# A change to a kernel

A Trainium2 kernel in raw Bass. Each change is traced through the code before it is run; then its result is given, and at the end why.

## The inputs

From the reference program:

~~~python
D_MODEL = 1024
BATCH = 1
SEQ = 512
DEPTH = 1
NSA_HEADS = 8
NSA_KV_GROUPS = 2
NSA_HEAD_DIM = 64
CMP_BLOCK = 32
CMP_STRIDE = 16
CMP_HIDDEN = 128
SEL_BLOCK = 64
SEL_TOPK = 8
WINDOW = 512
Q_BLOCK = 128
GLA_HEADS = 4
GLA_DK = 64
GLA_DV = 128
GLA_CHUNK = 64
GLA_LOWRANK = 16
GLA_TAU = 16.0
D_FF = 2816
EPS = 1e-6
NEG_INF = -1e30
FORCE = 1e9
NSA_Q_W = NSA_HEADS * NSA_HEAD_DIM
NSA_KV_W = NSA_KV_GROUPS * NSA_HEAD_DIM
GLA_K_W = GLA_HEADS * GLA_DK
GLA_V_W = GLA_HEADS * GLA_DV
D_MIX = NSA_Q_W + GLA_V_W
IN_SPLITS = (NSA_Q_W, NSA_KV_W, NSA_KV_W, NSA_KV_W, NSA_KV_W, NSA_KV_W, NSA_KV_W, NSA_HEADS * 3, GLA_K_W, GLA_K_W, GLA_V_W, GLA_V_W, GLA_LOWRANK)
D_IN_PROJ = sum(IN_SPLITS)
D_POOL = D_MODEL
POOL_GROUPS = 4
POOL_GROUP_DIM = D_POOL // POOL_GROUPS
POOL_WINDOWS = (2, 4, 8, 16)
D_MLSTM = D_MODEL
MLSTM_HEADS = 4
HEAD_DIM = D_MLSTM // MLSTM_HEADS
N_DIRS = 2
CONV_WIDTH = 5
CHUNK = 128
N_BRANCHES = 2
NEG_INIT = -1e30
_drawn_inputs = setup_inputs
def setup_inputs(seed=0):
    out = dict(first_inputs(seed))
    for name, value in second_inputs(seed + 1).items():
        if name != "x":
            out[name + "_2"] = value
    return out
def setup_inputs(seed=0):
    import zlib
    import numpy as np
    out = dict(_drawn_inputs(seed))
    spreads = {}
    factors = {'ffn1_norm': 3.915,
     'nsa_pe_k': 64.0,
     'nsa_pe_v': 32.961,
     'gla_norm': 21.793,
     'ffn2_norm': 5.996,
     'conv_qk_b_2': 8.0,
     'b_igate_2': 51.494,
     'nsa_w1_k': 5.354,
     'nsa_w2_k': 5.082}
    for name, (base, spread) in spreads.items():
        noise = np.random.default_rng([zlib.crc32(name.encode()), seed]).standard_normal(out[name].shape)
        drawn = base * np.exp(spread * noise) if base else spread * noise
        out[name] = __import__('jax').numpy.asarray(drawn.astype(out[name].dtype))
    for name, factor in factors.items():
        out[name] = (out[name] * factor).astype(out[name].dtype)
    return out
~~~

## The kernel

This version passes the check below. Parts that the changes do not touch are left out, as marked.

~~~python
from contextlib import ExitStack
import concourse.bass as bass
import numpy as np
from concourse import mybir
F32 = mybir.dt.float32
F32R = mybir.dt.float32r
I32 = mybir.dt.int32
ALU = mybir.AluOpType
ACT = mybir.ActivationFunctionType
AX = mybir.AxisListType
P = 128
T = 512
D = 1024
DC = D // P
TT = T // P
FF = 2816
FT = FF // P
EPS = 1e-6
NEG = -1e30
NH, NG, DH = 8, 2, 64
HPG = NH // NG
CMP_BLOCK, CMP_STRIDE, CMP_HID = 32, 16, 128
NCMP = (T - CMP_BLOCK) // CMP_STRIDE + 1
NC32 = NCMP + 1
GH, GDK, GDV, GC = 4, 64, 128, 64
LOWR = 16
MH, MD, MC = 4, 256, 128
NCH = T // MC
VW = MD + 1
Y_FREE = 2
POOL_W = (2, 4, 8, 16)
CONV = 5
MT_KC, MT_VC, MT_GATE, MT_GK, MT_GQ, MT_Q, MT_VS, MT_VW, MT_KS, MT_KW, MT_GR, MT_GV = (
    0, 1, 2, 3, 5, 7, 11, 12, 13, 14, 15, 19)
MTILES = 23
# ... lines 36 to 42 stand in the diff
HALF_BANK, ADD_BANK = 5, 7
O_AT = 2 * P
GO_BANKS = (6, 7, 5, 6)
LIN_SLOTS = 3
GO_SLOT = 15
GV_BANKS = (5, 7, 6, 4)
FFN_UNITS = 2 * FT + FT
U_FFN1 = 0
U_PROJ = U_FFN1 + FFN_UNITS
U_MIXOUT = U_PROJ + MTILES
U_FFN2 = U_MIXOUT + DC
V_UNITS = DC // 2
U_VALUES = (U_FFN2 + FFN_UNITS, U_FFN2 + FFN_UNITS + V_UNITS + 1)
U_GATES = U_VALUES[0] + V_UNITS
HEAD_UNITS = 8
U_HEADS = U_VALUES[1] + V_UNITS
U_GB = U_HEADS + MH * HEAD_UNITS
U_PB = U_GB + DC
U_POOL = U_PB + DC
U_MIX2 = U_POOL + 2 * DC
U_PA = U_MIX2 + 2
U_OUT = U_PA + 2 * DC
NUNITS = U_OUT + DC
CONSTS = {}
_at = 0
for _name, _width in (("ident", P), ("ones", P), ("eps", 1), ("one", 1), ("dist", T), ("keep", T),
# ... lines 69 to 85 left out
        self.engine, self.sem, self.n, self.offset = engine, sem, 0, 0
# ... lines 87 to 95 left out
def build(nc, dram, out):
    with ExitStack() as ctx:
        def sb(name, shape, dt=F32, scope=ctx):
            return scope.enter_context(nc.sbuf_tensor(name, shape, dt))
        def sem(name):
            return ctx.enter_context(nc.semaphore(name))
# ... lines 102 to 105 left out
        w_raw = sb("w_raw", [P, 2, D])
        w_hi = sb("w_hi", [P, 2, D], F32R)
        w_lo = sb("w_lo", [P, 2, D], F32R)
# ... lines 109 to 204 left out
        pooling.close()
        m_hi = sb("m_hi", [P, DC, T], F32R, second)
        m_lo = sb("m_lo", [P, DC, T], F32R, second)
        g_row = sb("g_row", [P, D], F32, second)
        second.close()
        dup = scr[:, 0:4, :]
        rows = scr[:, 4:8, :].rearrange("p a t -> p (a t)")[:, 0:2 * 16 * NG * NCMP].rearrange(
            "p (s l g n) -> p s l g n", s=2, l=16, g=NG)
        c_score = scr[:, 0:2, :].rearrange("p a t -> p (a t)").rearrange(
            "p (q h n) -> p q h n", q=TT, h=NH)
        prob = scr[:, 0:2 * RING, :]
        def turned(m, g):
            return third_t[:, g, :] if m % 3 == 2 else prob_t[:, 2 * (m % 3) + g, :]
        def tile_(t):
            return proj[:, kept(t), :]
        kst_tok = proj[:, 0:2, :].rearrange("p a t -> p (a t)").rearrange("p (q d) -> p q d", q=TT)
        k_in, q_in = proj[:, kept(MT_GK):kept(MT_GK) + 2, :], proj[:, kept(MT_GQ):kept(MT_GQ) + 2, :]
        o_tok = proj[:, kept(MT_GV):kept(MT_GV) + GH, :]
        square_junk = scr[:, 2 * RING, :]
        gated_v = proj[:, kept(MT_GR):kept(MT_GR) + GH, :]
        rows_of = [d_mat[:, 0, :], d_mat[:, 1, :], h_sum[:, 0, :], h_sum[:, 1, :]] + [
            q_sc[:, k // 2, k % 2, :] for k in range(4)]
        yb = scr[:, 0:2, :]
        a_tok, wk_tok, floor_tok = (scr[:, 6 + k // 2, k % 2 * 256:k % 2 * 256 + 256].rearrange("p (c r) -> p c r", c=NCH)
                                    for k in range(3))
# ... lines 230 to 236 stand in the diff
        tok_ready, tok_done = sem("tok_ready"), sem("tok_done")
        gate_done = sem("gate_done")
        rows_done = sem("rows_done")
        cmp_pe = sem("cmp_pe")
        gel_done = sem("gel_done")
        kvc_done = sem("kvc_done")
        cexp_ready, cexp_done, cprob_done = sem("cexp_ready"), sem("cexp_done"), sem("cprob_done")
        pct_done = [sem("pct_done_even"), sem("pct_done_odd")]
        bias_done = sem("bias_done")
        score_ready, neg_done, exp_done = sem("score_ready"), sem("neg_done"), sem("exp_done")
        prob_done, turn_ready, prob_t_done = sem("prob_done"), sem("turn_ready"), sem("prob_t_done")
        pv_done, oc_done = sem("pv_done"), sem("oc_done")
        o_hi_done, o_lo_done = sem("o_hi_done"), sem("o_lo_done")
        z_ready, gln_done, b_done, eb_done = sem("z_ready"), sem("gln_done"), sem("b_done"), sem("eb_done")
        kst_diff, kst_exp, kst_done = sem("kst_diff"), sem("kst_exp"), sem("kst_done")
        kst_turned, gv_turned = sem("kst_turned"), sem("gv_turned")
        kst_copied, gv_copied = sem("kst_copied"), sem("gv_copied")
        a_ready, a_done, a_used, i_used = sem("a_ready"), sem("a_done"), sem("a_used"), sem("i_used")
        add_ready, state_done = sem("add_ready"), sem("state_done")
        gsq_done, mean_sq = sem("gsq_done"), sem("mean_sq")
        root_bits, root_step = sem("root_bits"), sem("root_step")
        o_copied, go_scaled = sem("o_copied"), sem("go_scaled")
        rl_done = sem("rl_done")
        go_turned, go_done, go_hi, go_lo = sem("go_turned"), sem("go_done"), sem("go_hi"), sem("go_lo")
        raw_full = [sem("raw_full0"), sem("raw_full1")]
        w_hi_done, w_lo_done = sem("w_hi_done"), sem("w_lo_done")
        unit_done = sem("unit_done")
        small_in = sem("small_in")
        x_in = [sem(f"x_in{c}") for c in range(DC // 2)]
# ... lines 266 to 341 left out
        def stream(c):
            return hn_lo_done, c + 1
        def raw(n):
            return lambda c: (raw_lo_done, DC * n + c + 1)
        STREAM_BANKS = (5, 7)
        OPENING_BANKS = (4, 6, 0, 1, 2, 3, 0, 1)
        NM_BANKS, IN_BANKS = (7, 3), (4, 5)
        SQUARE_BANKS = {1: 1, 2: 2, 3: 3, 4: 7, 5: 0}
        def square_of(n, c):
            return ps[:, SQUARE_BANKS[c], :] if n == 0 and c in SQUARE_BANKS else scr[:, c, :]
        def head_bank(j, core):
            return j % 2 if core else OPENING_BANKS[j]
        def values_of(c, p):
            return v_aug[:, c, bass.ds(p * VW, VW)]
        def values_out_of(tt, half):
            return v_aug[:, tt, 2 * half * VW:(2 * half + 2) * VW].rearrange("p (h d) -> p h d", h=2)[:, :, 0:MD]
        def project_bank(u):
            return 2 + (u if u < 4 else u % 2)
        block = ctx.enter_context(nc.Block())
        def unit(c, per=0, i=0):
            assert per % 2 == 0
            return c + per * i, c // 2 + per // 2 * i, c % 2
        @block.sync
        def _(sp):
            def stream(c):
                sp.dma_start(x[:, c:c + 2, :], dram["x"][c * P:(c + 2) * P, :].rearrange("(a p) t -> p a t", p=P)
# ... lines 368 to 375 stand in the diff
            stream(6)
            for u in range(2, 4):
                sp.wait_ge(w_lo_done, u - 1)
                sp.dma_start(w_raw[:, u % 2, :], dram["units"][u]).then_inc(raw_full[u % 2], 16)
            sp.dma_start(const[:, FIRST_CONST:], dram["const"][:, FIRST_CONST:]).then_inc(rest_in, 16)
            with sp.Fori(2, (NUNITS + 1) // 2) as i:
                for slot in range(2):
                    sp.wait_ge(w_lo_done, 2 * i + slot - 1)
                    sp.dma_start(w_raw[:, slot, :],
                                 dram["units"][bass.ds(2 * i + slot, 1)].rearrange("u p n -> p (u n)")
                                 ).then_inc(raw_full[slot], 16)
            for n, (tt, half) in enumerate(PIECES):
                if n in POOL_ADDS:
                    sp.wait_ge(x_out_pool, POOL_ADDS.index(n) + 1)
                else:
                    sp.wait_ge(x_out, DVE_ADDS.index(n) + 1)
                sp.dma_start(out[tt * P:(tt + 1) * P, half * T:(half + 1) * T], scr[:, n, :]).then_inc(out_sem, 16)
            sp.wait_ge(out_sem, 16 * len(PIECES))
        @block.gpsimd
        def _(pool):
            def tail(u, slot):
                pool.wait_ge(w_hi_done, u + 1)
                nc.gpsimd.tensor_tensor(w_lo[:, slot, :], w_raw[:, slot, :], w_hi[:, slot, :].bitcast(F32),
                                        ALU.subtract).then_inc(w_lo_done, 1)
            def tails(first, end):
                if first % 2:
                    tail(first, 1)
                    first += 1
                with pool.Fori(first // 2, end // 2) as i:
                    for slot in range(2):
# ... lines 406 to 413 stand in the diff
            tails(U_FFN1 + 4, U_MIXOUT + 2)
            v, t, y = c_sum[:, 16:32], c_max[:, 16:32], g_col[:, :]
            pool.wait_ge(gsq_done, GH * TT)
            nc.gpsimd.tensor_scalar(v, y, 1.0 / GDV, EPS, ALU.mult, ALU.add).then_inc(mean_sq, 1)
            pool.wait_ge(root_bits, 1)
            nc.gpsimd.tensor_scalar(y, y, 2.0 ** -65 / 1.48, None, ALU.mult).then_inc(root_step, 1)
            for n in range(3):
                pool.wait_ge(root_step, 4 * n + 1)
                nc.gpsimd.tensor_tensor(t, y, v, ALU.mult).then_inc(root_step, 1)
                pool.wait_ge(root_step, 4 * n + 2)
                nc.gpsimd.tensor_tensor(t, t, y, ALU.mult).then_inc(root_step, 1)
                pool.wait_ge(root_step, 4 * n + 3)
                nc.gpsimd.tensor_scalar(t, t, -0.5, 1.5, ALU.mult, ALU.add).then_inc(root_step, 1)
                pool.wait_ge(root_step, 4 * n + 4)
                nc.gpsimd.tensor_tensor(y, y, t, ALU.mult).then_inc(root_step, 1)
            pool.wait_ge(root_step, 13)
            for tt in range(TT):
                own = o_tok[:, tt, :].rearrange("p (h d) -> p h d", h=GH)
                pool.wait_ge(o_copied, tt + 1)
                nc.gpsimd.tensor_tensor(own, own, g_col[:, tt * GH:(tt + 1) * GH].unsqueeze(2).to_broadcast([P, GH, GDV]), ALU.mult
                                        ).then_inc(go_scaled, 1)
            tails(U_MIXOUT + 2, U_FFN2 + 1)
            pool.wait_ge(w_lo_done, U_FFN2 + 2)
            tails(U_FFN2 + 2, NUNITS)
            for n in POOL_ADDS:
                pool.wait_ge(sum_done, n + 1)
                nc.gpsimd.tensor_tensor(sum_piece(n), sum_piece(n), x_piece(n), ALU.add).then_inc(x_out_pool, 1)
        @block.tensor
        def _(pe):
            def tile_unit(un, bank, hi, lo, chunks=None, first=0, amid=None, amid_at=1, home=None):
                u, _, slot = un
                pe.wait_ge(w_lo_done, u + 1)
                for n in range(DC):
                    k = (first + n) % DC
                    if chunks is not None:
                        pe.wait_ge(*chunks(k))
                    if amid is not None and n == amid_at:
                        amid()
                    at = slice(k * P, (k + 1) * P)
                    whi, wlo = (w_hi[:, slot, at], w_lo[:, slot, at]) if home is None else (home[0][:, at], home[1][:, at])
                    nc.tensor.matmul(ps[:, bank, :], whi, hi[:, k, :], start=(n == 0), stop=False)
                    nc.tensor.matmul(ps[:, bank, :], whi, lo[:, k, :], start=False, stop=False)
                    mm = nc.tensor.matmul(ps[:, bank, :], wlo, hi[:, k, :], start=False, stop=(n == DC - 1))
                mm.then_inc(unit_done, 1)
            def first_pair():
                pe.wait_ge(warm_set, 1)
                for n in range(WARM):
                    nc.tensor.matmul(ps[:, 6, :], warm.to_broadcast([P, P]), warm.to_broadcast([P, T]), start=True, stop=True)
                def high(u, k, stop=False):
                    pe.wait_ge(raw_hi_done, k + 1)
                    nc.tensor.matmul(ps[:, 4 + u, :], w_hi[:, u, k * P:(k + 1) * P], h_hi[:, k, :], start=(k == 0), stop=False)
                def rest(u, k, stop=False):
                    pe.wait_ge(raw_lo_done, k + 1)
                    return nc.tensor.matmul(ps[:, 4 + u, :], w_hi[:, u, k * P:(k + 1) * P], h_lo[:, k, :], start=False, stop=stop)
# ... lines 468 to 478 stand in the diff
                for k in range(3):
                    low(0, k)
                rest(0, 2)
                rest(1, 2)
                for k in range(3, 6):
                    high(0, k)
                    high(1, k)
                    low(0, k)
                pe.wait_ge(w_lo_done, 2)
                low(1, 0)
                rest(0, 3)
                rest(1, 3)
                for k in (6, 7):
                    high(0, k)
                    high(1, k)
                    low(0, k)
                    rest(0, k - 2)
                    rest(1, k - 2)
                for k in (1, 2):
                    low(1, k)
                rest(0, 6)
                rest(1, 6)
                low(1, 3)
                rest(0, 7, True).then_inc(unit_done, 1)
                rest(1, 7)
# ... lines 504 to 529 left out
            def ffn(u0, n, norm_of):
                def pair(i, first=False):
                    for f in range(2):
                        pe.wait_ge(hid_done, FT * n + 2 * i + f + 1)
                        for m in range(2):
# ... lines 535 to 538 left out
                            elif first and norm_of == 0 and m == 0:
# ... lines 540 to 546 left out
                            elif first and (f, m) == (1, 0):
# ... lines 548 to 551 left out
                def down(un, kp, half, start=False, stop=False):
                    u, _, slot = un
                    pe.wait_ge(w_lo_done, u + 1)
# ... lines 555 to 560 left out
                    for kk, dd in order:
                        at, (mv_hi, mv_lo) = (kk * 4 + dd) * P, moving[kk]
                        acc = ps[:, half * 4 + dd, :]
                        nc.tensor.matmul(acc, w_hi[:, slot, at:at + P], mv_hi, start=start and kk == 0, stop=False)
                        nc.tensor.matmul(acc, w_hi[:, slot, at:at + P], mv_lo, start=False, stop=False)
                        mm = nc.tensor.matmul(acc, w_lo[:, slot, at:at + P], mv_hi, start=False,
# ... lines 567 to 586 left out
            def project():
                for u in range(MTILES):
# ... lines 589 to 593 left out
                    elif u == 2:
                        row_of_roots(1)
                    elif u == 3:
                        decay_arguments()
                    elif u == 4:
                        turn_gates()
                    elif u == 7:
                        compress()
                    elif u == 9:
                        turn_compressed_hidden()
                    elif u == 10:
                        compressed_heads()
                    elif u == 11:
                        turn_state_keys()
                    elif u == 12:
                        compressed_scores()
                    elif u == 13:
                        turn_values()
                    elif u == 17:
                        turn_compressed()
                    elif u == 20:
# ... lines 615 to 618 left out
                    elif u == 21:
# ... lines 620 to 703 left out
            def attention():
# ... lines 705 to 788 left out
                for n in range(NBATCH):
# ... lines 790 to 804 left out
                    elif beside and step == 2:
# ... lines 806 to 831 left out
            def head_values(half):
                for n in range(V_UNITS):
                    u, _, slot = unit(U_VALUES[half] + n)
                    pe.wait_ge(w_lo_done, u + 1)
                    for kk in range(2):
# ... lines 837 to 839 left out
                        for tt in range(TT):
# ... lines 841 to 846 left out
                            nc.tensor.matmul(acc, h_hi[:, k, tok], w_hi[:, slot, at], start=(k == 0), stop=False)
                            nc.tensor.matmul(acc, h_lo[:, k, tok], w_hi[:, slot, at], start=False, stop=False)
                            mm = nc.tensor.matmul(acc, h_hi[:, k, tok], w_lo[:, slot, at], start=False, stop=(k == DC - 1))
# ... lines 850 to 863 left out
            def mlstm(h, units=True, core=True):
                p = h - 1
                def project(j):
                    if units:
# ... lines 868 to 870 left out
                        elif not core and j == 2:
                            pe.wait_ge(values_out, 2 * TT)
                        tile_unit(unit(U_HEADS + j, HEAD_UNITS, h), head_bank(j, core), n_hi, n_lo,
                                  stream if not core and j == 0 else None)
                    for i in () if units else GATE_B_AT[j]:
# ... lines 876 to 939 left out
                if core and units:
# ... lines 941 to 956 left out
            def pooled():
# ... lines 958 to 974 left out
                for n in range(2):
                    u, _, slot = unit(U_MIX2 + n)
                    pe.wait_ge(w_lo_done, u + 1)
                    if n:
                        pe.wait_ge(ev_done, EV_POOL + 2 * DC + 2)
                    for g in range(2):
                        for dt in range(2):
                            for ck in range(2):
# ... lines 983 to 986 left out
                                whi, wlo = w_hi[:, slot, at:at + P], w_lo[:, slot, at:at + P]
# ... lines 988 to 992 left out
            def output():
                steps = [(k, tt) for k in range(DC - 2) for tt in range(TT)] + [(DC - 2, 0), (DC - 2, 1)]
                pieces = [(k, tt, half, part) for k, tt in steps for half in range(2) for part in ("high", "low")]
                pieces += [(DC - 1, 0, half, part) for part in ("high", "low") for half in range(2)]
                pieces += [(DC - 1, 1, half, part) for half in range(2) for part in ("high", "low")]
                pieces += [(k, 2, half, part) for k in (DC - 2, DC - 1) for half in range(2) for part in ("high", "low")]
                pieces += [(k, TT - 1, half, part) for half in range(2) for k in (DC - 2, DC - 1) for part in ("high", "low")]
                for k, tt, half, part in pieces:
                    u, _, slot = unit(U_OUT + k)
                    if tt == 0 and half == 0:
                        if part == "high":
                            pe.wait_ge(w_hi_done, u + 1)
                            pe.wait_ge(m_lo_done, k + 1)
                        else:
                            pe.wait_ge(w_lo_done, u + 1)
                    if part == "high" and k == 0 and tt >= 2 and half == 0:
# ... lines 1009 to 1011 left out
                    if part == "high":
                        nc.tensor.matmul(acc, m_hi[:, k, tok], w_hi[:, slot, at], start=(k == 0), stop=False)
                        nc.tensor.matmul(acc, m_lo[:, k, tok], w_hi[:, slot, at], start=False, stop=False)
                        continue
                    mm = nc.tensor.matmul(acc, m_hi[:, k, tok], w_lo[:, slot, at], start=False, stop=(k == DC - 1))
                    if k == DC - 1 and (half == 1 or tt == TT - 1):
                        mm.then_inc(out_done, 1)
                    elif k < DC - 2 and tt == TT - 1 and half == 1:
# ... lines 1020 to 1025 left out
            ffn(U_FFN2, 1, 2)
            head_values(0)
            gates()
            head_values(1)
            mlstm(0, core=False)
            pe.wait_ge(tokrow_done, 1)
            with pe.Fori(1, MH) as h:
                mlstm(h)
            mlstm(MH, units=False)
            merge_b()
            pooled()
            merge_a()
            output()
        @block.scalar
        def _(act):
            def head(un):
                u, turn, slot = un
                act.wait_ge(raw_full[slot], 16 * (turn + 1))
                act.wait_ge(unit_done, u - 1)
                nc.scalar.activation(w_hi[:, slot, :], w_raw[:, slot, :], ACT.Copy).then_inc(w_hi_done, 1)
            def load_root():
                nc.scalar.activation(spare[:, :], c_("one"), ACT.Sqrt)
            def load_exponential():
                nc.scalar.activation(spare[:, :], c_("one"), ACT.Exp)
            def squares(n, lo, hi):
                for c in range(lo, hi):
# ... lines 1052 to 1064 stand in the diff
                nc.scalar.activation(r_col[:, :], ps[:, 0, 0:TT], ACT.Sqrt, scale=1.0 / D, bias=c_("eps")).then_inc(rms_done, 1)
            def root_row(n):
                act.wait_ge(spread_done, n + 1)
                nc.scalar.activation(r_row[:, :], ps[:, 6 if n == 3 else 1, :], ACT.Copy).then_inc(r_row_done, 1)
            def root_of_both():
                act.wait_ge(ssq_done, 4)
                nc.scalar.activation(x_col[:, :], ps[:, 5, 0:TT], ACT.Sqrt, scale=1.0 / D, bias=c_("eps")).then_inc(rms_done, 1)
                act.wait_ge(mean_done, 1)
                nc.scalar.activation(r_col[:, :], g_col[:, 0:TT], ACT.Sqrt, scale=1.0 / D, bias=c_("eps")).then_inc(rms_done, 1)
            def stream_head(c):
                act.wait_ge(hn_done, c + 1)
                nc.scalar.activation(n_hi[:, c, :], ps[:, STREAM_BANKS[c % 2], :], ACT.Copy).then_inc(hn_hi_done, 1)
            def ffn(u0, n, norm_of, gain):
                def pair(i, first=False):
                    for f in range(2):
                        if not (first and (f or norm_of == 0)):
                            head(unit(u0 + 2 * f + 2, 4, i))
                        if first and f == 0:
                            head(unit(u0 + 3))
                            root(norm_of)
                            if norm_of == 0:
                                nc.scalar.activation(g_col[:, 0:1], c_("one"), ACT.Silu)
                                root_row(norm_of)
                                head(unit(u0 + 4))
                            else:
                                head(unit(u0 + 4))
# ... lines 1091 to 1096 left out
                        nc.scalar.activation(hid_hi[:, bass.ds(2 * i + f, 1), :].rearrange("p a t -> p (a t)"),
                                             hid[:, f, :], ACT.Copy).then_inc(hid_hi_done, 1)
# ... lines 1099 to 1121 left out
            def project():
                act.wait_ge(unit_done, U_PROJ)
                act.dma_start(w1[:, :, :, :].rearrange("p s l n -> p (s l n)"), dram["w1"]).then_inc(w1_in, 16)
                act.dma_start(cbias[:, :], dram["cbias"]).then_inc(w1_in, 16)
                def take(u):
# ... lines 1127 to 1129 left out
                    elif u == 2:
                        root_row(1)
                    elif MT_GR < u <= MT_GR + GH:
# ... lines 1133 to 1136 left out
                for u in range(MTILES):
# ... lines 1138 to 1140 left out
                    elif u == 4:
                        decay_arguments()
                    elif u == 5:
                        logarithms()
                    elif u in (6, 7):
                        decays(u - 6)
                    elif u == 8:
# ... lines 1148 to 1154 left out
                    elif u == 9:
                        act.wait_ge(cmp_pe, 2)
                        nc.scalar.activation(gel[:, 0, 0:NG * NCMP], ps[:, 1, 0:NG * NCMP], ACT.Copy).then_inc(gel_done, 1)
                        for g in range(NG):
                            own = ps[:, 1, 64 + g * NCMP:64 + g * NCMP + NC32].unsqueeze(1).to_broadcast([P, HPG, NC32])
                            nc.scalar.activation(gel_four[:, g, :].rearrange("p (j n) -> p j n", j=HPG), own, ACT.Copy
                                                 ).then_inc(gel_done, 1)
                    elif u == 14:
# ... lines 1163 to 1165 left out
                    elif u == 18:
                        act.wait_ge(cmp_pe, 6)
                        nc.scalar.activation(pc_t[:, 1, :], ps[:, 5, :], ACT.Copy).then_inc(pct_done[1], 1)
                    elif u == 20:
                        load_exponential()
                        exponent(0)
                    elif u == 21:
# ... lines 1173 to 1175 left out
            def linear_values(h):
                act.wait_ge(gv_turned, h + 1)
                nc.scalar.activation(gv_tok[:, :, h * GDV:(h + 1) * GDV],
                                     ps[:, GV_BANKS[h], :].rearrange("p (q d) -> p q d", q=TT), ACT.Copy
# ... lines 1180 to 1213 left out
            def attention():
                def copy(n):
                    if n >= 3:
                        act.wait_ge(pv_done, n - 2)
                    for g in range(NG):
                        act.wait_ge(turn_ready, 2 * n + g + 1)
                        nc.scalar.activation(turned(n, g), ps[:, 2 + g, :], ACT.Copy).then_inc(prob_t_done, 1)
                def head_of(j):
                    act.wait_ge(oc_done, j + 1)
                    nc.scalar.activation(o_hi[:, j, :], ps[:, PV_BANK, :], ACT.Copy).then_inc(o_hi_done, 1)
# ... lines 1224 to 1229 left out
                def linear_head(h):
                    act.wait_ge(go_done, TT)
                    nc.scalar.activation(h_hi[:, 4 + h, :], gated_v[:, h, :], ACT.Copy).then_inc(go_hi, 1)
# ... lines 1233 to 1261 left out
            def take_values(half):
                act.wait_ge(unit_done, U_VALUES[half] + V_UNITS)
                for tt in range(TT):
                    nc.scalar.activation(values_out_of(tt, half), ps[:, tt, :].rearrange("p (h d) -> p h d", h=2), ACT.Copy,
                                         scale=r_col[:, tt:tt + 1]).then_inc(values_out, 1)
            def values_and_gates():
                act.wait_ge(unit_done, U_VALUES[0])
                act.dma_start(q_sc[:, 1, :, :].rearrange("p a t -> p (a t)"), dram["row_const"]).then_inc(rows_in, 16)
# ... lines 1270 to 1289 left out
            def scale_x(c):
                nc.scalar.activation(x[:, c, :], x[:, c, :], ACT.Copy, scale=p_("g_final", c, c + 1)).then_inc(xg_done, 1)
# ... lines 1292 to 1298 left out
            def row_exponentials():
# ... lines 1300 to 1305 left out
                nc.scalar.activation(row_m[0:64, :], raw_m, ACT.Copy)
                nc.scalar.activation(row_i[0:64, :], raw_i, ACT.Copy).then_inc(row_exp, 1)
            def mlstm(h, units=True, core=True):
# ... lines 1309 to 1322 left out
                def centre(j):
# ... lines 1324 to 1327 left out
                    nc.scalar.activation(scr[:, 2 + j % 2, :], ps[:, head_bank(j, core), :], ACT.Copy,
                                         scale=p_("conv_w")[:, bass.ds(at, 1)])
                def project(j):
                    if core or j != 3:
                        head(unit(U_HEADS + j + 2, HEAD_UNITS, h))
                    if j < 4:
# ... lines 1334 to 1336 left out
                        take(j, qk_pad[:, j % 2, CONV // 2:CONV // 2 + T], ACT.Copy)
                    elif j < 6:
# ... lines 1339 to 1356 left out
                def y_head():
                    for e in range(2):
                        act.wait_ge(y_done, Y_FREE + 2 * p + e + 1)
                        nc.scalar.activation(y_hi[:, bass.ds(2 * p + e, 1), :].rearrange("p a t -> p (a t)"),
                                             yb[:, e, :], ACT.Copy).then_inc(y_hi_done, 1)
                before = {1: [lambda: decays(0), lambda: decays(1)], 6: [squared, root], HEAD_UNITS: [y_head]}
                for j in range(HEAD_UNITS + 1):
                    for part in before.get(j, ()) if core else ():
                        part()
                    if units and j < HEAD_UNITS:
# ... lines 1367 to 1373 left out
                    for i in () if units else GATE_B_AT_ACT[j]:
# ... lines 1375 to 1384 left out
            def merge_a():
                with act.Fori(0, DC // 2) as i:
                    for j in range(2):
# ... lines 1388 to 1395 left out
                        nc.scalar.activation(m_hi[:, at, :], merged[:, at, :], ACT.Copy).then_inc(m_hi_done, 1)
            def pooled():
                act.wait_ge(mg_done, DC + 2)
                act.dma_start(inv_count[:, :, :].rearrange("p w t -> p (w t)"), dram["inv_count"]).then_inc(inv_in, 16)
                def pool_head(c):
                    act.wait_ge(pool_done, c + 1)
                    nc.scalar.activation(y_hi[:, c, :], scr[:, c, :], ACT.Copy).then_inc(y_hi_done, 1)
                for j in range(DC):
# ... lines 1404 to 1409 left out
                    nc.scalar.activation(u_pad[:, j % 2, 8:8 + T], ps[:, 2 + j % 2, :], ACT.Copy).then_inc(ev_done, 1)
# ... lines 1411 to 1413 left out
                    for tt in range(TT):
                        at = slice(tt * P, (tt + 1) * P)
                        ins = nc.scalar.activation(x[:, j, at], ps[:, 4 + j % 4, at], ACT.Copy, scale=x_col[:, tt:tt + 1])
                    ins.then_inc(xt_done, 1)
                for j in range(DC):
# ... lines 1419 to 1421 left out
                    if j == 0:
                        pool_head(DC - 1)
                        act.dma_start(g_row[:, :], dram["g_post_row"]).then_inc(g_row_in, 16)
                for n in range(2):
                    head(unit(U_MIX2 + n + 2))
                    for c in range(4 * n, 4 * n + 4):
                        act.wait_ge(y_done, Y_FREE + 2 * MH + c + 1)
                        nc.scalar.activation(y_hi[:, c, :], scr[:, c, :], ACT.Copy).then_inc(y_hi_done, 1)
            def output():
                for i in range(DC - 2):
                    head(unit(U_OUT + i + 2))
                load_root()
                for tt in range(TT - 1):
                    act.wait_ge(out_done, tt + 1)
                    nc.scalar.activation(merged[:, 2 * (tt % 2):2 * (tt % 2) + 2, :], ps[:, 2 * tt:2 * tt + 2, :], ACT.Square,
                                         accum_out=g_col[:, tt:tt + 1]).then_inc(osq_done, 1)
                    act.wait_ge(osq_done, tt + 1)
                    nc.scalar.activation(r_col[:, tt:tt + 1], g_col[:, tt:tt + 1], ACT.Sqrt, scale=1.0 / D, bias=c_("eps")
                                         ).then_inc(orms_done, 1)
                for half in range(2):
                    act.wait_ge(out_done, TT + half)
                    nc.scalar.activation(merged[:, 2 + half, :], ps[:, 2 * TT - 2 + half, :], ACT.Square,
                                         accum_out=g_col[:, TT - 1 + half:TT + half]).then_inc(osq_done, 1)
                    act.wait_ge(osq_done, TT + half)
                    if half == 0:
                        nc.scalar.activation(g_col[:, TT - 1:TT], g_col[:, TT - 1:TT], ACT.Identity, scale=1.0 / D,
                                             bias=c_("eps")).then_inc(half_done, 1)
                act.wait_ge(half_done, 1)
                nc.scalar.activation(r_col[:, TT - 1:TT], g_col[:, TT:TT + 1], ACT.Sqrt, scale=1.0 / D, bias=g_col[:, TT - 1:TT]
                                     ).then_inc(orms_done, 1)
            link = Chain(act, act_chain).link
            act.dma_start(param[:, 0:DC], dram["param"][:, 0:DC]).then_inc(gain_in, 16)
            act.wait_ge(spare_done, 1)
            nc.scalar.activation(spare[:, :], spare[:, :], ACT.Copy)
            act.wait_ge(gain_in, 16)
            def first_head(u):
# ... lines 1458 to 1466 stand in the diff
                raw_head(0, c, "g_ffn1")
            squares(0, 0, 4)
            act.wait_ge(raw_full[0], 32)
            nc.scalar.activation(third_hi, w_raw[:, 0, :], ACT.Copy).then_inc(w_hi_done, 1)
            squares(0, 4, DC)
            act.wait_ge(small_in, 16)
            act.wait_ge(param_in, 16)
            load_root()
            ffn(U_FFN1, 0, 0, "g_mix")
            project()
            attention()
            to_stream(U_MIXOUT, 2, "g_ffn2")
            act.wait_ge(both_done, 1)
            ffn(U_FFN2, 1, 2, "both")
            values_and_gates()
            mlstm(0, core=False)
            with act.Fori(1, MH) as h:
                mlstm(h)
            mlstm(MH, units=False)
            merge_b()
            pooled()
            merge_a()
            output()
        @block.vector
        def _(dve):
            chain = Chain(dve, dve_chain)
            def raw_tail(n, c, gain):
                dve.wait_ge(raw_hi_done, DC * n + c + 1)
                nc.vector.scalar_tensor_tensor(h_lo[:, c, :], x[:, c, :], weight(gain, c), h_hi[:, c, :].bitcast(F32),
                                               ALU.mult, ALU.subtract).then_inc(raw_lo_done, 1)
# ... lines 1497 to 1520 left out
            def ffn(u0, n, norm_of, gain):
# ... lines 1522 to 1524 left out
                with dve.Fori(0, FT // 2) as i:
                    chain.enter(i, 2)
                    for f in range(2):
# ... lines 1528 to 1537 left out
                        nc.vector.tensor_tensor(hid_lo[:, at, :].rearrange("p a t -> p (a t)"), hid[:, f, :],
                                                hid_hi[:, at, :].rearrange("p a t -> p (a t)").bitcast(F32),
                                                ALU.subtract).then_inc(hid_lo_done, 1)
# ... lines 1541 to 1565 left out
            def beside_projections():
# ... lines 1567 to 1584 left out
                for m in range(2):
                    s = [gtmp[:, 4 * m + k, :] for k in range(4)]
                    dve.wait_ge(gln_done, m + 1)
                    chain.link(nc.vector.scalar_tensor_tensor(s[2], s[0], 0.0, s[1], ALU.min, ALU.subtract))
                    nc.vector.tensor_tensor_scan(s[3], c_("keep"), s[2], 0.0, ALU.mult, ALU.add).then_inc(b_done, 1)
                take(7, 8)
                for m in range(2):
# ... lines 1592 to 1595 left out
                    nc.vector.tensor_tensor(s[2].rearrange("p (n c) -> p n c", c=GC), last, b3, ALU.subtract
# ... lines 1597 to 1633 left out
                nc.vector.tensor_tensor(sc3, sc3, rep_(c_max[:, :]), ALU.subtract).then_inc(cexp_ready, 1)
# ... lines 1635 to 1678 left out
            def attention():
# ... lines 1680 to 1692 left out
                def tail_of(j):
                    dve.wait_ge(o_hi_done, j + 1)
                    nc.vector.tensor_tensor(o_lo[:, j, :], ps[:, PV_BANK, :], o_hi[:, j, :].bitcast(F32),
                                            ALU.subtract).then_inc(o_lo_done, 1)
# ... lines 1697 to 1729 left out
                def linear_tail(h):
                    dve.wait_ge(go_hi, h + 1)
                    nc.vector.tensor_tensor(h_lo[:, 4 + h, :], gated_v[:, h, :], h_hi[:, 4 + h, :].bitcast(F32), ALU.subtract
                                            ).then_inc(go_lo, 1)
                def linear(n):
                    tt, step = (n - 1) // LIN_SLOTS, (n - 1) % LIN_SLOTS
                    if 1 <= n <= TT * LIN_SLOTS:
                        if step == 0:
                            linear_mask(tt)
                        elif step == 1:
# ... lines 1740 to 1744 left out
                    elif n == TT * LIN_SLOTS + 1:
# ... lines 1746 to 1748 left out
                    elif GO_SLOT <= n < GO_SLOT + TT:
# ... lines 1750 to 1765 left out
            def to_stream(u0, n, gain):
# ... lines 1767 to 1776 left out
                dve.wait_ge(w_lo_done, u)
                dve.wait_ge(w_hi_done, u + 1)
                nc.vector.tensor_tensor(w_lo[:, slot, :], w_raw[:, slot, :], w_hi[:, slot, :].bitcast(F32), ALU.subtract
                                        ).then_inc(w_lo_done, 1)
# ... lines 1781 to 1786 left out
            def stream_rest(c):
                dve.wait_ge(hn_hi_done, c + 1)
                nc.vector.tensor_tensor(n_lo[:, c, :], ps[:, STREAM_BANKS[c % 2], :], n_hi[:, c, :].bitcast(F32), ALU.subtract
# ... lines 1790 to 1805 left out
            def gates():
# ... lines 1807 to 1810 left out
                chain.link(nc.vector.scalar_tensor_tensor(a[64:128], z[64:128], 0.0, cm[64:128], ALU.min, ALU.subtract))
# ... lines 1812 to 1816 left out
                chain.link(nc.vector.tensor_tensor(a[0:64], z[0:64], b[0:64], ALU.subtract))
# ... lines 1818 to 1820 left out
            def row_ends():
# ... lines 1822 to 1833 left out
                nc.vector.tensor_tensor(kp, mb, ma, ALU.subtract).then_inc(edge_done, 1)
# ... lines 1835 to 1841 left out
                for r in (fwd, bwd):
                    nc.vector.tensor_tensor(chunks(raw_i, r), spread(mb, r), chunks(raw_m, r), ALU.subtract)
                    nc.vector.tensor_tensor(chunks(rows_of[2], r), chunks(a, r), spread(ma, r), ALU.subtract)
# ... lines 1845 to 1853 left out
            def row_columns():
                dve.wait_ge(row_exp, 1)
                for row, raw in ((row_m, raw_m), (row_i, raw_i)):
                    nc.vector.tensor_tensor(row[64:P, :], raw, row[0:64, :].bitcast(F32), ALU.subtract)
# ... lines 1858 to 1863 left out
            def mlstm(h, units=True, core=True):
# ... lines 1865 to 1957 left out
                def y_tail():
                    for e in range(2):
                        dve.wait_ge(y_hi_done, 2 * p + e + 1)
                        at = bass.ds(2 * p + e, 1)
                        nc.vector.tensor_tensor(y_lo[:, at, :].rearrange("p a t -> p (a t)"), yb[:, e, :],
                                                y_hi[:, at, :].rearrange("p a t -> p (a t)").bitcast(F32), ALU.subtract
# ... lines 1964 to 1979 left out
                run(units, (convolve, 0))
                run(core, (step, 0), (step, 1))
                run(units, (convolve, 1))
                run(core, (step, 2), (step, 3))
                run(units, (convolve, 2))
                run(core, (step, 4), (step, 5))
                run(units, (convolve, 3))
                run(core, (step, 6), (step, 7), (roots,))
                run(units, (gate_product, 0), (gate_product, 1))
# ... lines 1989 to 1996 left out
            def merge_a():
                with dve.Fori(0, DC // 2) as i:
                    chain.enter(i, 2)
                    for j in range(2):
# ... lines 2001 to 2007 left out
                        nc.vector.tensor_tensor(m_lo[:, at, :], merged[:, at, :], m_hi[:, at, :].bitcast(F32),
                                                ALU.subtract).then_inc(m_lo_done, 1)
                    chain.leave(DC // 2)
            def pooled():
# ... lines 2012 to 2014 left out
                def tail(c, first):
                    dve.wait_ge(y_hi_done, first + c + 1)
                    nc.vector.tensor_tensor(y_lo[:, c, :], scr[:, c, :], y_hi[:, c, :].bitcast(F32), ALU.subtract
                                            ).then_inc(y_lo_done, 1)
                for c in range(DC):
# ... lines 2020 to 2031 left out
                    nc.vector.tensor_tensor(scr[:, c, :], scr[:, c, :], u[:, 8:8 + T], ALU.subtract).then_inc(pool_done, 1)
                    if c >= 1:
                        tail(c - 1, DC)
                tail(DC - 1, DC)
                for n in range(2):
# ... lines 2037 to 2039 left out
                        nc.vector.scalar_tensor_tensor(scr[:, c, :], ps[:, 4 - 4 * n + c % 4, :], p_("pool_scale", c, c + 1),
                                                       silu_z[:, c, :], ALU.mult, ALU.mult).then_inc(y_done, 1)
                    for c in range(4 * n, 4 * n + 4):
                        tail(c, 2 * DC)
            def output():
                dve.wait_ge(g_row_in, 16)
                dve.wait_ge(xt_done, DC)
                for n, (tt, half) in enumerate(PIECES):
                    if half == 0:
                        dve.wait_ge(orms_done, tt + 1)
                        chain.link(nc.vector.reciprocal(r_col[:, tt:tt + 1], r_col[:, tt:tt + 1]))
                    nc.vector.scalar_tensor_tensor(scr[:, n, :], ps[:, n, :], r_col[:, tt:tt + 1], g_row[:, half * T:(half + 1) * T],
                                                   ALU.mult, ALU.mult).then_inc(sum_done, 1)
                    if half == 1 and n in DVE_ADDS:
                        for done in (n - 1, n):
                            dve.wait_ge(sum_done, done + 1)
                            nc.vector.tensor_tensor(sum_piece(done), sum_piece(done), x_piece(done), ALU.add
                                                    ).then_inc(x_out, 1)
            for credit in (ev_done, mg_done):
                dve.sem_inc(credit, 2)
            dve.sem_inc(y_done, Y_FREE)
            dve.sem_inc(hid_done, 2)
            dve.sem_inc(proj_done, 2)
            dve.sem_inc(o_lo_done, 1)
            nc.vector.memset(warm, 1.0).then_inc(warm_set, 1)
            nc.vector.memset(spare[:, :], 1.0).then_inc(spare_done, 1)
# ... lines 2066 to 2071 stand in the diff
            dve.wait_ge(small_in, 16)
            dve.wait_ge(param_in, 16)
            ffn(U_FFN1, 0, 0, "g_mix")
            beside_projections()
            attention()
            to_stream(U_MIXOUT, 2, "g_ffn2")
            chain.link(nc.vector.tensor_tensor(g_square, p_("g_final"), p_("g_final"), ALU.mult))
            nc.vector.tensor_tensor(g_both, p_("g_final"), p_("g_pre"), ALU.mult).then_inc(both_done, 1)
            dve.wait_ge(both_done, 1)
            ffn(U_FFN2, 1, 2, "both")
            first_stream()
            mlstm(0, core=False)
            with dve.Fori(1, MH) as h:
                chain.enter(h - 1, MLSTM_LINKS)
                mlstm(h)
                chain.leave(MH - 1)
            mlstm(MH, units=False)
            merge_b()
            pooled()
            merge_a()
            output()
def constants():
    c = np.zeros((P, CONST_COLS), np.float32)
    def put(name, value):
        at, width = CONSTS[name]
        c[:, at:at + width] = value
# ... lines 2098 to 2134 left out
def layout(i):
# ... lines 2136 to 2158 left out
    units = np.concatenate(
# ... lines 2160 to 2167 left out
    assert units.shape[0] == NUNITS, (units.shape, NUNITS)
# ... lines 2169 to 2195 left out
    return {"x": i["x"][0].T, "units": units, "param": param, "const": const, "w1": w1, "cbias": cbias,
            "inv_count": inv, "row_const": row_const,
            "g_post_row": np.broadcast_to(i["norm_post_g_2"][0].reshape(1, D), (P, D))}
def kernel(**inputs):
# ... lines 2200 to 2203 left out
    dram = {k[3:]: nc.dram_tensor(k, a.shape, mybir.dt.from_np(a.dtype), kind="ExternalInput").ap()
            for k, a in arrays.items()}
    out = nc.dram_tensor("out", (T, D), F32, kind="ExternalOutput").ap()
    build(nc, dram, out)
    r = run_bass_kernel_spmd(nc, [arrays], core_ids=[0])
    return r.results[0]["out"][None]
~~~

## The check

Each version is built for the chip and then run in the instruction-level simulator with its race detector on. The run must end, and the outputs must be finite and agree with the reference within bounds. A version can fail by a data race, a semaphore race, a deadlock, NaN or inf, wrong values, a read of memory that it has not written, or a refusal by the build. The simulator fills memory that was never written with NaN and refuses most reads of bytes that still belong to an earlier tile.

## Change 1, to the kernel above

~~~diff
--- before.py
+++ after.py
@@ -36,7 +36,7 @@
 def kept(t):
     return t if t < MT_Q else t - HPG
 RING = 3
-WARM = 3
+WARM = 2
 POOL_ADDS = (0, 1, 4, 5)
 DVE_ADDS = (2, 3, 6, 7)
 PV_BANK = 4
@@ -230,7 +230,7 @@
         h_tok = h_sum[:, :, :].rearrange("p e t -> p (e t)").rearrange("p (c d) -> p c d", c=NCH)
         sq_junk = d_mat[:, :, :].rearrange("p e t -> p (e t)").rearrange("p (c d) -> p c d", c=NCH)
         raw_m, raw_i, raw_f = (rows_of[k][0:64] for k in (4, 6, 7))
-        warm_set = sem("warm_set")
+        warm_set, half_in, first_hi = sem("warm_set"), sem("half_in"), sem("first_hi")
         proj_done = sem("proj_done")
         w1_in = sem("w1_in")
         dup_in = sem("dup_in")
@@ -368,8 +368,10 @@
                              ).then_inc(x_in[c // 2], 16)
             def weights(u):
                 sp.dma_start(w_raw[:, u, :], dram["units"][u]).then_inc(raw_full[u], 16)
-            stream(0)
-            weights(0)
+            for c in range(2):
+                sp.dma_start(x[:, c, :], dram["x"][c * P:(c + 1) * P, :]).then_inc(x_in[0], 16)
+                sp.dma_start(w_raw[:, 0, c * T:(c + 1) * T], dram["units"][0][:, c * T:(c + 1) * T]
+                             ).then_inc(half_in if c == 0 else raw_full[0], 16)
             weights(1)
             stream(2)
             stream(4)
@@ -406,8 +408,9 @@
                         tail(2 * i + slot, slot)
                 if end % 2:
                     tail(end - 1, 0)
+            pool.wait_ge(first_hi, 1)
             tail(0, 0)
-            tail(1, 1)
+            pool.wait_ge(w_lo_done, 2)
             pool.wait_ge(w_hi_done, 3)
             nc.gpsimd.tensor_tensor(third_lo, w_raw[:, 0, :], third_hi.bitcast(F32), ALU.subtract).then_inc(w_lo_done, 1)
             tail(3, 1)
@@ -468,11 +471,15 @@
                 def low(u, k, stop=False):
                     return nc.tensor.matmul(ps[:, 4 + u, :], w_lo[:, u, k * P:(k + 1) * P], h_hi[:, k, :], start=False,
                                             stop=stop)
-                for u in range(2):
-                    pe.wait_ge(w_hi_done, u + 1)
-                    for k in range(2):
-                        high(u, k)
-                        rest(u, k)
+                pe.wait_ge(first_hi, 1)
+                for k in range(2):
+                    high(0, k)
+                    rest(0, k)
+                pe.wait_ge(w_hi_done, 1)
+                pe.wait_ge(w_hi_done, 2)
+                for k in range(2):
+                    high(1, k)
+                    rest(1, k)
                 high(0, 2)
                 high(1, 2)
                 pe.wait_ge(w_lo_done, 1)
@@ -1052,13 +1059,13 @@
                     if n:
                         act.wait_ge(x_done, DC * n + c + 1)
                     else:
-                        act.wait_ge(x_in[c // 2], 16)
+                        act.wait_ge(x_in[c // 2], 16 * (2 if c < 2 else 1))
                     nc.scalar.activation(square_of(n, c), x[:, c, :], ACT.Square).then_inc(sq_done, 1)
             def raw_head(n, c, gain):
                 if n:
                     act.wait_ge(x_done, DC * n + c + 1)
                 else:
-                    act.wait_ge(x_in[c // 2], 16)
+                    act.wait_ge(x_in[c // 2], 16 * (c + 1 if c < 2 else 1))
                 nc.scalar.activation(h_hi[:, c, :], x[:, c, :], ACT.Copy, scale=weight(gain, c)).then_inc(raw_hi_done, 1)
             def root(n):
                 act.wait_ge(ssq_done, n + 1)
@@ -1458,9 +1465,13 @@
                 act.wait_ge(raw_full[u], 16)
                 nc.scalar.activation(w_hi[:, u, :], w_raw[:, u, :], ACT.Copy).then_inc(w_hi_done, 1)
             for c in range(DC):
-                if c == 2:
-                    for u in range(2):
-                        first_head(u)
+                if c == 1:
+                    act.wait_ge(half_in, 16)
+                    nc.scalar.activation(w_hi[:, 0, 0:T], w_raw[:, 0, 0:T], ACT.Copy).then_inc(first_hi, 1)
+                elif c == 2:
+                    act.wait_ge(raw_full[0], 16)
+                    nc.scalar.activation(w_hi[:, 0, T:], w_raw[:, 0, T:], ACT.Copy).then_inc(w_hi_done, 1)
+                    first_head(1)
                     act.dma_start(const[:, 0:FIRST_CONST], dram["const"][:, 0:FIRST_CONST]).then_inc(small_in, 16)
                 elif c == 6:
                     act.dma_start(param[:, DC:], dram["param"][:, DC:]).then_inc(param_in, 16)
@@ -2066,6 +2077,10 @@
             dve.sem_inc(x_done, DC)
             dve.wait_ge(gain_in, 16)
             for c in range(DC):
+                if c == 2:
+                    dve.wait_ge(w_lo_done, 1)
+                    dve.wait_ge(w_hi_done, 2)
+                    nc.vector.tensor_tensor(w_lo[:, 1, :], w_raw[:, 1, :], w_hi[:, 1, :].bitcast(F32), ALU.subtract).then_inc(w_lo_done, 1)
                 raw_tail(0, c, "g_ffn1")
             for c in range(1, DC):
                 add_square(0, c)
~~~

### Trace

1. The diff, hunk by hunk.
- Hunk 1: `WARM` goes from 3 to 2; one fewer warm-up matmul into PSUM bank 6.
- Hunk 2: new semaphores `half_in` and `first_hi`.
- Hunk 3 (SP): `stream(0)` and `weights(0)` become four DMAs: `x[:, 0, :]` and `x[:, 1, :]`, both on `x_in[0]`; `w_raw[:, 0, 0:512]` on `half_in`; `w_raw[:, 0, 512:1024]` on `raw_full[0]`.
- Hunk 4 (Pool): a wait on `first_hi`; `tail(1, 1)` is replaced by a wait `w_lo_done >= 2`.
- Hunk 5 (PE): unit 0, k = 0 and 1, waits on `first_hi`; unit 1 waits on `w_hi_done` 1 and 2; banks 4 and 5.
- Hunk 6 (ACT): the `x_in[0]` thresholds in `squares` and `raw_head`.
- Hunk 7 (ACT): the copy into `w_hi[:, 0, :]` is split in halves, signalled by `first_hi` and `w_hi_done`.
- Hunk 8 (DVE): the tail of unit 1 into `w_lo[:, 1, :]` moves here, at c == 2.

2. `x_in[0]`, increments. Before the change one DMA carried chunks 0 and 1 and raised `x_in[0]` by 16. Now SP issues, with no wait between them:
- c = 0: `x[:, 0, :]`, `x_in[0]` += 16; `w_raw[:, 0, 0:512]`, `half_in` += 16.
- c = 1: `x[:, 1, :]`, `x_in[0]` += 16; `w_raw[:, 0, 512:1024]`, `raw_full[0]` += 16.
The two x transfers are in flight together on one semaphore, whose final value is 32.

3. `x_in[0]`, waits. `raw_head` waits for `16 * (c + 1 if c < 2 else 1)`: c = 0 waits for 16, c = 1 for 32, c = 2 for `x_in[1] >= 16`, c = 7 for `x_in[3] >= 16`. `squares(0, ...)` waits for `16 * (2 if c < 2 else 1)`: 32 for c = 0 and 1. A value of 32 needs every increment of both transfers, so those three waits are sound.

4. Does `x_in[0] >= 16` mean that `x[:, 0, :]` has landed? The Trainium skill, "DMA: Bandwidth & Descriptors", states that a DMA runs on up to 16 engines that finish independently, each posting its own +1, that completion is not first-in first-out per issuing engine, and that with two DMAs in flight on one semaphore the early completions of the later one can fill the count awaited for the earlier one. Each transfer spans 128 partitions and uses 16 engines. Nine increments from chunk 0 and seven from chunk 1 give 16, with part of chunk 0 still outstanding.

5. Is there another line that orders the read? On ACT the lines before `raw_head(0, 0, "g_ffn1")` are the `param` DMA, `wait_ge(spare_done, 1)`, a copy of `spare`, and `wait_ge(gain_in, 16)`; none concerns x. The wait on `half_in` comes only at c == 1. On SP nothing waits on `x_in[0]` before the second x transfer is issued. So the activation `h_hi[:, 0, :] <- x[:, 0, :]` is guarded only by a wait that different increments can meet. `raw_tail(0, 0)` on DVE reads `x[:, 0, :]` behind `raw_hi_done >= 1` and inherits the same gap. This is a semaphore race at the first wait on x.

6. `half_in` and `raw_full[0]`. `half_in` has one DMA and one wait for 16. `raw_full[0]` gets 16 from the second half; the next increment is the DMA of unit 2, issued after `sp.wait_ge(w_lo_done, 1)`. That count comes from Pool's `tail(0, 0)`, behind `w_hi_done >= 1`, which ACT raises after `wait_ge(raw_full[0], 16)`. The wait for 16 is therefore met by one transfer, and the later `wait_ge(raw_full[0], 32)` keeps its meaning.

7. Pool's `tail(0, 0)` reads all 1024 columns of `w_raw[:, 0, :]` and `w_hi[:, 0, :]`. Columns 0:512 are covered by `pool.wait_ge(first_hi, 1)`, raised by the copy behind `half_in`. Columns 512:1024 are covered by `w_hi_done >= 1`. The overwrite of slot 0 by unit 2 follows `w_lo_done >= 1`, after both copies and the tail have read it.

8. `w_lo_done` with two producers. Value 1 comes from Pool's `tail(0, 0)`. DVE waits for `w_lo_done >= 1` and `w_hi_done >= 2`, then raises it to 2. Pool waits for `w_lo_done >= 2` before the `third_lo` subtract raises it to 3; `tail(3, 1)` follows on Pool, as before. Values 1, 2 and 3 are chained by waits, so `pe.wait_ge(w_lo_done, 2)` and SP's wait for 2 before unit 3 both still mean that `w_lo[:, 1, :]` is written and `w_raw[:, 1, :]` is read. The removed `tail(1, 1)` carried the wait `w_hi_done >= 2`, which DVE now holds.

9. The new DVE subtract. Its inputs are two SBUF tensors starting at partition 0, so the quadrant hang does not apply. `w_raw[:, 1, :]` landed under `raw_full[1] >= 16` in `first_head(1)`, ahead of `w_hi_done` = 2. The output is F32R with an F32 bitcast input, the form in which `raw_tail`'s neighbours such as the `to_stream` subtract write `w_lo`; the Trainium skill does not say more on F32R outputs. Its neighbours `raw_tail(0, 1)` and `raw_tail(0, 2)` write `h_lo`, a different tensor.

10. PE reads. `high(0, k)` and `rest(0, k)` for k = 0, 1 read `w_hi[:, 0, 0:256]`, inside the half that `first_hi` covers. Columns from 512 on (k >= 4) are read after `w_hi_done >= 1`. Unit 1 follows `w_hi_done >= 2`. `start=(k == 0)` is still the first matmul in bank 4 and in bank 5. The warm-up matmuls each start and stop their own group in bank 6, so dropping one alters no value.

11. Is there a cycle? ACT raises `first_hi`, `w_hi_done` 1 and 2 and `raw_hi_done` on DMA semaphores alone. Pool's first tail needs only those. DVE at c == 2 needs Pool's value 1 and ACT's value 2. PE's `rest(0, 2)` needs `raw_lo_done >= 3`, which DVE raises right after the subtract, without any PE count. Pool's wait for 2 needs DVE only. ACT's `wait_ge(raw_full[0], 32)` needs `w_lo_done >= 1`. Every wait resolves, so no deadlock is expected.

12. Other readers of x that wait on `x_in[0]` may stand in lines left out, such as `add_square`; they are not judged here.

13. Weighing. One fault stands in the printed lines: `act.wait_ge(x_in[0], 16)` in `raw_head(0, 0)`, with two unordered transfers raising that semaphore to 32. The ambiguity is present on every schedule and is met at the very first use of x, before the read of `x[:, 0, :]` that it fails to guard. A data race on that read ranks second, as its consequence. The weight path, the `w_lo_done` chain and the PSUM groups close on quoted waits. The forecast is a semaphore race on `x_in[0]`.

Verdict before the run: it fails with a semaphore race (chance of passing: 6 in 100).

### Result

The version failed with a semaphore race.

~~~text
SemaphoreRace: Activation (I-5111) waits for semaphore $163 x_in0 >= 16, which can be met by SP (I-52) (incremented it to 16) and also by SP (I-54) (incremented it to 32): on hardware the wait may pass after either.
~~~

## Trying a fix

Steps 2 to 5 of the trace found this fault. The Activation wait I-5111, x_in0 >= 16, is the one in raw_head for c = 0; SP's I-52 and I-54 are the two x transfers that raise it to 16 and 32. Chunk 0 needs its own semaphore.

~~~diff
--- before.py
+++ after.py
@@ -232,4 +232,5 @@
         raw_m, raw_i, raw_f = (rows_of[k][0:64] for k in (4, 6, 7))
         warm_set, half_in, first_hi = sem("warm_set"), sem("half_in"), sem("first_hi")
+        x_first = sem("x_first")
         proj_done = sem("proj_done")
         w1_in = sem("w1_in")
@@ -370,5 +371,5 @@
                 sp.dma_start(w_raw[:, u, :], dram["units"][u]).then_inc(raw_full[u], 16)
             for c in range(2):
-                sp.dma_start(x[:, c, :], dram["x"][c * P:(c + 1) * P, :]).then_inc(x_in[0], 16)
+                sp.dma_start(x[:, c, :], dram["x"][c * P:(c + 1) * P, :]).then_inc(x_first if c == 0 else x_in[0], 16)
                 sp.dma_start(w_raw[:, 0, c * T:(c + 1) * T], dram["units"][0][:, c * T:(c + 1) * T]
                              ).then_inc(half_in if c == 0 else raw_full[0], 16)
@@ -1060,5 +1061,5 @@
                         act.wait_ge(x_done, DC * n + c + 1)
                     else:
-                        act.wait_ge(x_in[c // 2], 16 * (2 if c < 2 else 1))
+                        act.wait_ge(x_in[c // 2], 16)
                     nc.scalar.activation(square_of(n, c), x[:, c, :], ACT.Square).then_inc(sq_done, 1)
             def raw_head(n, c, gain):
@@ -1066,5 +1067,5 @@
                     act.wait_ge(x_done, DC * n + c + 1)
                 else:
-                    act.wait_ge(x_in[c // 2], 16 * (c + 1 if c < 2 else 1))
+                    act.wait_ge(x_first if c == 0 else x_in[c // 2], 16)
                 nc.scalar.activation(h_hi[:, c, :], x[:, c, :], ACT.Copy, scale=weight(gain, c)).then_inc(raw_hi_done, 1)
             def root(n):
~~~

Each of x_first and x_in[0] now has one transfer and a final value of 16, so no wait can be met by another transfer. squares for c = 0 follows raw_head for c = 0 on ACT, which has already waited for chunk 0. New risks are one more semaphore, a left-out reader of x_in[0] that expects both chunks, and a later fault that the first message hid. The printed w_lo_done chain closes, so a pass is likely. Chance of passing: 85 in 100.

The patched version passed the check.

The run confirms that one transfer per semaphore removes the race, and that no left-out reader needs `x_in[0]` to cover both chunks; the patched version was not run on a chip. The patch cures the fault, adds no order beyond what is needed, and gives up no part of the change but the shared semaphore. In `squares`, chunk 0 is covered by the `x_first` wait that ACT has already passed in `raw_head`. The printed lines show no other place to mend.

## Why change 1 failed

The deciding rule comes from the Trainium skill, "DMA: Bandwidth & Descriptors": up to 16 engines each post +1 independently, so two transfers in flight on one semaphore can fill each other's count, and a wait for one of them alone needs a semaphore that the other does not raise. Before the change one DMA carried both chunks, so 16 was its full count.

A chip is exposed too: that page records stale partitions on trn2 from this pattern, so `h_hi[:, 0, :]` could be computed from a partly landed chunk (not run for this kernel).

The trace in hindsight. Steps 4 and 5 decided it. Step 11 is false in one detail: ACT does not reach `first_hi`, `w_hi_done` and `raw_hi_done` on DMA semaphores alone, since it first passes `act.wait_ge(spare_done, 1)`, which a DVE memset raises; that memset has no wait before it, so the finding of no cycle stands. Step 12 left other readers of x open, and step 9 rested on analogy for the F32R output. The patched version keeps that subtract, the split weight load and the `w_lo_done` chain unchanged, so the build accepts them and the checker raises nothing on them. The data race that step 13 ranked second is absent from the patched version, where `x_first` guards that read.

To carry over. When one DMA is split into several that are in flight together, check every wait on their semaphore: a threshold below the sum of all their increments does not show that a given one of them is complete. A reader that must start before all have landed can wait on a semaphore raised by its own transfer alone, or the later transfers can be issued only after its wait; a reader that waits for the full sum may share the semaphore.
